# A change to a kernel

A Trainium2 kernel in raw Bass. Each change is traced through the code before it is run; then its result is given, and at the end why.

## The inputs

From the reference program:

~~~python
D_MODEL = 1024
BATCH = 1
SEQ = 512
DEPTH = 2
CHUNK = 64
N_MIXERS = 2
N_A_LAYERS = (DEPTH + 1) // 2
N_B_LAYERS = DEPTH // 2
SGU_CHUNK = 2 * CHUNK
SGU_HALF = D_MODEL
SGU_GROUPS = 16
SGU_GROUP_DIM = SGU_HALF // SGU_GROUPS
RWKV_HEAD_DIM = 64
RWKV_HEADS = D_MODEL // RWKV_HEAD_DIM
DECAY_LORA = 64
AAA_LORA = 64
GATE_LORA = 160
GN_EPS = 64e-5
N_SHIFT_MIX = 6
FFN_DIM = 2816
CONV_WIDTH = 3
RMS_EPS = 1e-6
GRID_W = 64
NORM_EPS = 1e-6
NA_HEADS = 8
NA_HEAD_DIM = 64
NA_WIDTH = NA_HEADS * NA_HEAD_DIM
NA_KH_MAX = 8
NA_KW = 16
SSD_D_INNER = D_MODEL
SSD_HEAD_DIM = 64
SSD_HEADS = SSD_D_INNER // SSD_HEAD_DIM
SSD_GROUPS = 4
SSD_STATE = 128
SSD_CONV = 4
SSD_CHUNK = 128
SSD_CONV_DIM = SSD_D_INNER + 2 * SSD_GROUPS * SSD_STATE
DT_MIN = 0.001
DT_MAX = 0.1
EVEN_SPLITS = [NA_WIDTH, 2 * NA_WIDTH, 3 * NA_WIDTH,
               3 * NA_WIDTH + SSD_D_INNER,
               3 * NA_WIDTH + SSD_D_INNER + SSD_CONV_DIM]
EVEN_MIX_WIDTH = NA_WIDTH + SSD_D_INNER
def setup_inputs(seed=0):
    out = dict(first_inputs(seed))
    for name, value in second_inputs(seed + 1).items():
        if name != "x":
            out[name + "_2"] = value
    return out
def setup_inputs(seed=0):
    import zlib
    import numpy as np
    out = dict(_drawn_inputs(seed))
    spreads = {}
    factors = {'sgu_g_v': 3.076,
     'rwkv_w1': 8.0,
     'rwkv_w2': 8.0,
     'rwkv_a1': 8.0,
     'rwkv_a2': 8.0,
     'rwkv_ln_b': 4.823,
     'na_q_norm_2': 8.0,
     'na_k_norm_2': 8.0,
     'na_rel_bias_2': 8.0,
     'ssd_conv_b_2': 5.096,
     'ssd_D_2': 7.26,
     'ssd_out_norm_2': 3.558,
     'odd_mix_norm_2': 8.0,
     'gqa_q_norm_2': 8.0,
     'gqa_k_norm_2': 8.0,
     'ffn_norm_2': 3.324}
    for name, (base, spread) in spreads.items():
        noise = np.random.default_rng([zlib.crc32(name.encode()), seed]).standard_normal(out[name].shape)
        drawn = base * np.exp(spread * noise) if base else spread * noise
        out[name] = __import__('jax').numpy.asarray(drawn.astype(out[name].dtype))
    for name, factor in factors.items():
        out[name] = (out[name] * factor).astype(out[name].dtype)
    return out
~~~

## The kernel

This version passes the check below. Parts that the changes do not touch are left out, as marked.

~~~python
from contextlib import ExitStack, contextmanager
import numpy as np
import concourse.bass as bass
from concourse import mybir
F32 = mybir.dt.float32
F32R = mybir.dt.float32r
ACT = mybir.ActivationFunctionType
ALU = mybir.AluOpType
AX = mybir.AxisListType.X
P = 128
T = 512
D = 1024
KD = D // P
CH = 128
NCH = T // CH
FFN = 2816
KF = FFN // P
HD = 64
NH = 16
R = 4
# ... lines 21 to 31 left out
def places(parts):
    at, out = 0, {}
# ... lines 34 to 39 left out
def build(nc, dram, out):
    with ExitStack() as whole:
# ... lines 42 to 46 left out
        arena = sbuf("arena", [P, 64, T])
# ... lines 48 to 53 left out
        spare = nc.alloc_sbuf_tensor_at("spare", [P, 4, T], F32, offset=high_at)
# ... lines 55 to 60 left out
        psum = whole.enter_context(nc.psum_tensor("psum", [P, 8, T], F32))
# ... lines 62 to 68 left out
        def phase(*names):
            sems = [nc.alloc_semaphore(f"{n}_{phases[0]}") for n in names]
            phases[0] += 1
            with nc.Block() as block:
                yield block, *sems
            for s in sems:
                nc.gpsimd.sem_clear(s)
                nc.release_semaphore(s)
# ... lines 77 to 95 left out
        def flat(x):
            return x.rearrange("p a t -> p (a t)")
        def span(i, n):
            return flat(arena[:, i:i + n, :])
        ORDER = ["sgu_in", "sgu_out", "up0", "down0", "rwkv_r", "rwkv_k", "rwkv_v", "rwkv_o", "up1", "down1",
# ... lines 101 to 106 left out
        class Stream:
# ... lines 108 to 115 left out
            def place(self, r):
                m, part = divmod(r, len(self.parts))
                k0, nk = self.parts[part]
                return m, k0, nk, part == len(self.parts) - 1
# ... lines 120 to 136 left out
        def load_stream(sp, name):
# ... lines 138 to 145 left out
            at = ORDER.index(name) + 1
# ... lines 147 to 150 left out
        class Inputs:
# ... lines 152 to 159 left out
            def high(self, act):
                for i in range(self.n):
                    if self.gain:
                        act.wait_ge(input_scaled, self.scaled_before + i + 1)
                    nc.scalar.activation(self.parts(i)[0], self.whole_tile(i), ACT.Copy).then_inc(input_high, 1)
# ... lines 165 to 181 left out
        def products(pe, name, rhs, taken, inputs=None):
            st = Stream(name)
            def body(g):
                for r in range(st.body):
# ... lines 186 to 189 left out
                    for k in range(nk):
# ... lines 191 to 199 left out
                        mm = nc.tensor.matmul(psum[:, m, :], ring_low[:, r % R, blk], x_high,
                                              start=False, stop=end)
                    mm.then_inc(unit_done, 1)
            loop(pe, st.groups, body)
        def split_high(act, st, g, r):
# ... lines 205 to 209 left out
            nc.scalar.activation(high_r[:, r % HIGHS, 0:nk * P], ring[:, r % R, 0:nk * P], ACT.Copy).then_inc(unit_high, 1)
# ... lines 211 to 278 left out
        def split_tiles(n, src, parts):
            with phase("high_done", "low_done") as (block, high_done, low_done):
                @block.scalar
                def _(act):
                    for i in range(n):
                        nc.scalar.activation(parts(i)[0], src(i), ACT.Copy).then_inc(high_done, 1)
# ... lines 285 to 290 left out
        def norm(src, dst, n, gather, spread, gain, scale, guard, guard_op, parts=None, squares_ready=False):
            with phase("squared", "summed", "guarded", "rooted", "inverted", "spread_done", "scaled", "high_done",
# ... lines 293 to 298 left out
                def _(act):
# ... lines 300 to 305 left out
                    for i in range(n if parts and not leave else 0):
                        act.wait_ge(scaled, i + 1)
                        nc.scalar.activation(parts(i)[0], rows[:, 2 + i % 2, :], ACT.Copy).then_inc(high_done, 1)
# ... lines 309 to 378 left out
        def copy_on(eng, dst, src):
            if eng == "vector":
                return nc.vector.tensor_copy(dst, src)
            return nc.scalar.activation(dst, src, ACT.Copy)
# ... lines 383 to 400 left out
        def conv_ffn(layer):
# ... lines 402 to 406 left out
            with phase("biased", "conv_mid", "conv_done", "gated", "multiplied", "hidden_high", "hidden_low") as \
# ... lines 408 to 449 left out
        def swiglu(layer):
            inputs = ffn_input(lambda i: col("ffn2_g", layer * KD + i))
            name = f"up{layer + 2}"
            with phase("gated", "multiplied", "taken", "hidden_high", "hidden_low") as \
# ... lines 454 to 465 left out
                def _(act):
                    def read(g, r, done):
# ... lines 468 to 471 left out
                        else:
                            nc.scalar.activation(work[:, r // 2, :], psum[:, r, :], ACT.Copy).then_inc(taken, 2)
# ... lines 474 to 486 left out
        with phase("loaded") as (block, loaded):
# ... lines 488 to 497 left out
        def sgu():
# ... lines 499 to 502 left out
            with phase("taken", "ws_loaded", "masked") as (block, taken, ws_loaded, masked):
# ... lines 504 to 511 left out
                def _(dve):
                    split_and_read(dve, "sgu_in", split_low, inputs=inputs)
                    dve.wait_ge(ws_loaded, 16)
                    nc.vector.tensor_tensor(wcv, wcv, con("le").unsqueeze(1).to_broadcast([P, NH, P]),
                                            ALU.mult).then_inc(masked, 1)
# ... lines 517 to 527 left out
            with phase("mixed", "read") as (block, mixed, read):
# ... lines 529 to 547 left out
        def rwkv():
            XN, XX, MX, RR, KK, VV, WW, AA = (8 * i for i in range(8))
# ... lines 550 to 553 left out
            lw1 = span(RR, 5)[:, 0:8 * 288].rearrange("p (k n) -> p k n", k=KD)
            w2 = span(XN, 2)
            a2 = span(XN + 2, 2)
            with phase("loaded", "shifted") as (block, loaded, shifted):
                @block.sync
                def _(sp):
                    sp.dma_start(span(RR, 5)[:, 0:8 * 288], dram["lora1"]).then_inc(loaded, 16)
# ... lines 561 to 567 left out
            def mix(which, i, to):
                return nc.vector.scalar_tensor_tensor(out=tile_of(arena, i + to), in0=tile_of(arena, i + XX),
# ... lines 570 to 579 left out
            LOW_RANK = ((1, [(0, 64, 0, ACT.Tanh)]), (4, [(64, 64, 1, ACT.Copy)]),
                        (5, [(128, 128, 2, ACT.Sigmoid), (256, 32, 3, ACT.Sigmoid)]))
            with phase("mixed", "mix_used", "kept", "cleared", "first_mixed", "mixed_high", "mixed_low") as \
                    (block, mixed, mix_used, kept, cleared, first_mixed, mixed_high, mixed_low):
                @block.vector
                def _(dve):
                    for n, (which, _) in enumerate(LOW_RANK):
                        for i in range(KD):
# ... lines 588 to 590 left out
                            if n == 0:
                                mix(0, i, AA).then_inc(first_mixed, 1)
                @block.tensor
                def _(pe):
                    for n, (which, parts) in enumerate(LOW_RANK):
                        for k in range(KD):
                            pe.wait_ge(mixed, n * KD + k + 1)
                            for at, m, row, _ in parts:
                                mm = nc.tensor.matmul(psum[0:m, row, :], lw1[:, k, at:at + m], arena[:, MX + k, :],
                                                      start=(k == 0), stop=(k == KD - 1))
                            mm.then_inc(mix_used, 1)
                @block.scalar
                def _(act):
                    for n, (which, parts) in enumerate(LOW_RANK):
                        act.wait_ge(mix_used, (n + 1) * KD)
                        for at, m, row, func in parts:
                            nc.scalar.activation(rows[0:m, row, :], psum[0:m, row, :], func).then_inc(kept, 1)
                @block.gpsimd
                def _(pool):
                    nc.gpsimd.memset(rows[HD:P, 0:2, :], 0.0).then_inc(cleared, 1)
                    pool.wait_ge(cleared, 1)
                    part(pool, VV, AA, first_mixed, mixed_high, mixed_low)
            for name, dst, high, low, ahead in (("rwkv_r", RR, VV, AA, (2, WW, MX)), ("rwkv_k", KK, WW, MX, (3, XN, AA)),
                                                ("rwkv_v", VV, XN, AA, None)):
                with phase("mixed", "mixed_high", "mixed_low", "taken") as (block, mixed, mixed_high, mixed_low, taken):
# ... lines 616 to 619 left out
                    def _(dve):
                        def mix_ahead(g, m, done):
                            which, _, to = ahead
                            mix(which, g * R + m, to).then_inc(mixed, 1)
# ... lines 624 to 628 left out
                    def _(act):
                        def read(g, m, done):
                            done()
                            nc.scalar.activation(tile_of(arena, g * R + (m + dst)), psum[:, m, :], ACT.Copy).then_inc(taken, 1)
# ... lines 633 to 638 left out
            with phase("loaded_w", "loaded_a", "cleared", "summed", "kept") as (block, loaded_w, loaded_a, cleared, summed, kept):
                @block.vector
                def _(dve):
                    for w in (w2, a2):
                        nc.vector.memset(w[HD:P, :], 0.0).then_inc(cleared, 1)
# ... lines 644 to 647 left out
                jobs = [(w2, 0, WW, "w0", m) for m in range(KD)] + [(a2, 1, AA, "a0", m) for m in range(KD)]
                @block.tensor
                def _(pe):
                    for n, (w, row, dst, bias, m) in enumerate(jobs):
                        if m == 0:
                            pe.wait_ge(loaded_a if n else loaded_w, 16)
                            pe.wait_ge(cleared, 2 if n else 1)
# ... lines 655 to 659 left out
                def _(act):
                    for n, (w, row, dst, bias, m) in enumerate(jobs):
# ... lines 662 to 664 left out
            with phase("scaled") as (block, scaled):
                @block.vector
                def _(dve):
                    for i in range(KD):
                        nc.vector.tensor_scalar(arena[:, XN + i, :], arena[:, KK + i, :], col("k_k", i), None,
# ... lines 670 to 677 left out
            with phase("tmp_done", "k_done", "rk_done", "bonus_scaled", "summed", "scanned", "mid_done", "centred", "less") as \
                    (block, tmp_done, k_done, rk_done, bonus_scaled, summed, scanned, mid_done, centred, less):
                @block.vector
                def _(dve):
                    for i in range(KD):
                        if i >= 4:
                            dve.wait_ge(k_done, i - 3)
                        nc.vector.tensor_scalar(work[:, i % 4, :], arena[:, AA + i, :], -1.0, col("k_a", i),
                                                ALU.add, ALU.mult).then_inc(tmp_done, 1)
                        for c in range(NCH):
                            s = slice(c * CH, (c + 1) * CH)
                            nc.vector.tensor_tensor_scan(arena[:, XX + i, s], con("ones"), arena[:, WW + i, s], 0.0,
                                                         ALU.mult, ALU.add).then_inc(scanned, 1)
                        dve.wait_ge(tmp_done, i + 1)
                        nc.vector.scalar_tensor_tensor(out=arena[:, KK + i, :], in0=work[:, i % 4, :], scalar=1.0,
                                                       in1=arena[:, KK + i, :], op0=ALU.add, op1=ALU.mult).then_inc(k_done, 1)
# ... lines 694 to 697 left out
                    nc.vector.tensor_tensor(sums, sums, small[:, 0:32].unsqueeze(2).to_broadcast([P, 32, CH]),
                                            ALU.subtract).then_inc(centred, 1)
                    dve.wait_ge(centred, 1)
                    nc.vector.tensor_tensor(whole_of(WW), whole_of(XX), whole_of(WW), ALU.subtract).then_inc(less, 1)
# ... lines 702 to 704 left out
                def _(pool):
                    for i in range(KD):
                        m = arena[:, MX + i, :]
                        pool.wait_ge(k_done, i + 1)
                        nc.gpsimd.tensor_tensor(m, arena[:, RR + i, :], arena[:, KK + i, :], ALU.mult).then_inc(rk_done, 1)
                @block.scalar
                def _(act):
                    for i in range(KD):
                        act.wait_ge(rk_done, i + 1)
                        nc.scalar.activation(arena[:, MX + i, :], arena[:, MX + i, :], ACT.Copy, scale=col("r_k", i)).then_inc(bonus_scaled, 1)
                @block.tensor
                def _(pe):
                    pe.wait_ge(bonus_scaled, KD)
                    for c in range(NCH):
                        for i in range(KD):
                            mm = nc.tensor.matmul(psum[:, 0, c * NH + 2 * i:c * NH + 2 * i + 2],
                                                  arena[:, MX + i, c * CH:(c + 1) * CH], con("halves", 2),
                                                  start=True, stop=True)
                    mm.then_inc(summed, 1)
            with phase("b_done", "e1", "e2", "e3", "mids", "hats", "ends", "bonus_kept") as \
                    (block, b_done, e1, e2, e3, mids, hats, ends, bonus_kept):
                @block.scalar
                def _(act):
# ... lines 728 to 730 left out
                    nc.scalar.activation(whole_of(WW), whole_of(WW), ACT.Exp, scale=-EXP_HALF).then_inc(e3, 1)
                    nc.scalar.activation(small[:, 96:128], small[:, 0:32], ACT.Exp, scale=-EXP_HALF).then_inc(mids, 1)
                @block.gpsimd
                def _(pool):
                    nc.gpsimd.tensor_tensor(whole_of(AA), whole_of(XN), whole_of(AA), ALU.mult).then_inc(b_done, 1)
                @block.vector
                def _(dve):
                    dve.wait_ge(e1, 1)
                    nc.vector.tensor_tensor(whole_of(RR), whole_of(RR), whole_of(MX), ALU.mult).then_inc(hats, 1)
# ... lines 740 to 742 left out
                    nc.vector.tensor_tensor(whole_of(KK), whole_of(KK), whole_of(XX), ALU.mult).then_inc(hats, 1)
                    dve.wait_ge(e3, 1)
                    nc.vector.scalar_tensor_tensor(out=whole_of(WW), in0=whole_of(WW), scalar=-1.0, in1=whole_of(XN),
                                                   op0=ALU.mult, op1=ALU.mult).then_inc(hats, 1)
                    dve.wait_ge(b_done, 1)
                    nc.vector.tensor_tensor(whole_of(AA), whole_of(AA), whole_of(XX), ALU.mult).then_inc(hats, 1)
                    dve.wait_ge(mids, 1)
                    dve.wait_ge(ends, 1)
                    nc.vector.tensor_tensor(scl[:, :, 0:3], end[:, :, 0:3],
                                            small[:, 96:128].rearrange("p (i c) -> p i c", c=NCH)[:, :, 1:4],
                                            ALU.mult).then_inc(ends, 1)
            vt = whole_of(MX).rearrange("p (c f) -> p c f", c=NCH)
            to_tokens(lambda j: arena[:, VV + j, :], KD, vt)
            yt = whole_of(VV).rearrange("p (c f) -> p c f", c=NCH)
            bufs = []
            for s in (XN, XX):
                w = whole_of(s)
                bufs.append(dict(
                    m=w[:, 0:2048].rearrange("p (k h t) -> p k h t", k=4, h=4),
                    x=w[:, 2048:3072].rearrange("p (k h t) -> p k h t", k=2, h=4),
                    xf=w[:, 2048:3072], lb=w[:, 3072:3584].rearrange("p (h t) -> p h t", h=4),
# ... lines 764 to 770 stand in the diff
            LEVELS, UNITS, LAST = 6, 4 * NCH, 4 * (NCH - 1)
            def per_head(ap):
# ... lines 773 to 782 stand in the diff
                def _(pe):
# ... lines 784 to 798 stand in the diff
                        if 0 < u <= LAST:
                            pe.wait_ge(s_kept, 2 * u)
                        if c < NCH - 1:
                            for w, slot in enumerate((AA, KK)):
                                for i in range(2):
                                    tr = nc.tensor.transpose(psum[:, 5, (2 * w + i) * P:(2 * w + i + 1) * P],
                                                             arena[:, slot + i0 + i, cs], con("ident"))
                            tr.then_inc(bk_turned, 1)
                        pe.wait_ge(masked, 5 * u + 5)
                        if c:
                            pe.wait_ge(s_kept, 2 * (u - 3))
                        for j in range(4):
                            if c and j % 2 == 0:
                                nc.tensor.matmul(psum[:, 6, j * HD:(j + 2) * HD], arena[:, WW + i0 + j // 2, cs],
                                                 state[:, i0 + j // 2, :], start=True, stop=False)
                            mm = nc.tensor.matmul(psum[:, 6, j * HD:(j + 1) * HD], bufs[u % 2]["m"][:, AK, j, :],
                                                  values(u, j), start=(c == 0), stop=(c == 0 or j % 2 == 1))
                        mm.then_inc(z_done, 1)
# ... lines 817 to 819 left out
                    def corrections(u):
                        pe.wait_ge(z_kept, u + 1)
                        pe.wait_ge(xt_added, LEVELS * (u + 1))
                        for j in range(4):
                            mm = nc.tensor.matmul(psum[:, 6, 4 * HD + j * HD:4 * HD + (j + 1) * HD],
                                                  bufs[u % 2]["x"][:, 1, j, :], z[:, j * HD:(j + 1) * HD], start=True, stop=True)
                        mm.then_inc(sa_done, 1)
                    def output(u):
                        c, cs, i0 = place(u)
# ... lines 829 to 831 left out
                        for j in range(4):
                            if c and j % 2 == 0:
                                nc.tensor.matmul(psum[:, 7, j * HD:(j + 2) * HD], arena[:, RR + i0 + j // 2, cs],
                                                 state[:, i0 + j // 2, :], start=True, stop=False)
                            o = psum[:, 7, j * HD:(j + 1) * HD]
                            nc.tensor.matmul(o, bufs[u % 2]["m"][:, RB, j, :], sa[:, j * HD:(j + 1) * HD], start=(c == 0), stop=False)
                            mm = nc.tensor.matmul(o, bufs[u % 2]["m"][:, RK, j, :], values(u, j), start=False,
                                                  stop=(c == 0 or j % 2 == 1))
                        mm.then_inc(y_done, 1)
                    def change(u):
                        if u >= LAST:
                            return
                        pe.wait_ge(bk_kept, u + 1)
                        for i in range(2):
                            o = psum[:, 5, i * P:(i + 1) * P]
                            nc.tensor.matmul(o, bk[:, i * P:(i + 1) * P], sa[:, i * P:(i + 1) * P], start=True, stop=False)
                            mm = nc.tensor.matmul(o, bk[:, (2 + i) * P:(3 + i) * P], values(u, 2 * i, 2), start=False, stop=True)
                        mm.then_inc(s_done, 1)
                    def fill(u, l, late):
                        if u and l < 3:
                            step = {(0, 0): corrections_in, (1, 0): corrections, (2, 0): output, (2, 1): change}.get((l, late))
                            if step:
                                step(u - 1)
                        if u + 1 < UNITS and 3 <= l and not (l == 5 and late):
                            score(u + 1, 2 * (l - 3) + late)
                    for n in range(5):
                        score(0, n)
                    for u in range(UNITS):
                        x = bufs[u % 2]["x"]
                        for l in range(LEVELS):
                            pe.wait_ge(lb_ready, LEVELS * u + l + 1)
                            if l == 0:
                                pe.wait_ge(ones_added, u + 1)
                            else:
                                pe.wait_ge(x_added, 5 * u + l)
                            for j in range(4):
                                mm = nc.tensor.matmul(psum[:, 0, j * P:(j + 1) * P], bufs[u % 2]["lb"][:, j, :],
                                                      x[:, 0, j, :], start=True, stop=True)
                            mm.then_inc(t1_done, 1)
                            fill(u, l, 0)
                            pe.wait_ge(t1_kept, LEVELS * u + l + 1)
                            if u or l:
                                pe.wait_ge(xt_added, LEVELS * u + l)
                            for which in ((1, 2) if l < 5 else (2,)):
                                for j in range(4):
                                    t1, xt = bufs[u % 2]["t1"][:, j, :], x[:, 1, j, :]
                                    lhs, rhs = (xt, t1) if which == 1 else (t1, xt)
                                    mm = nc.tensor.matmul(psum[:, which, j * P:(j + 1) * P], lhs, rhs, start=True, stop=True)
                                mm.then_inc(p_done if which == 1 else pt_done, 1)
                            fill(u, l, 1)
                    for step in (corrections_in, corrections, output):
# ... lines 883 to 899 stand in the diff
                            nc.scalar.activation(bufs[u % 2]["t1f"], psum[:, 0, :], ACT.Copy).then_inc(t1_kept, 1)
# ... lines 901 to 908 stand in the diff
                        kind, job = KINDS[n], 5 * u + n
                        if n == 0 and u >= 2:
                            dve.wait_ge(y_done, u - 1)
# ... lines 912 to 918 stand in the diff
                        nc.vector.tensor_copy(z, psum[:, 6, 0:4 * HD]).then_inc(z_kept, 1)
                    def keep_sa(u):
                        dve.wait_ge(sa_done, u + 1)
                        nc.vector.tensor_copy(sa, psum[:, 6, 4 * HD:8 * HD]).then_inc(sa_kept, 1)
                    def keep_y(u):
                        dve.wait_ge(y_done, u + 1)
                        q = u % 4
                        nc.vector.tensor_copy(yt[:, u // 4, q * 4 * HD:(q + 1) * 4 * HD], psum[:, 7, 0:4 * HD]).then_inc(y_kept, 1)
                    def keep_state(u):
                        if u >= LAST:
                            return
                        c, cs, i0 = place(u)
                        dve.wait_ge(s_done, u + 1)
                        dve.wait_ge(y_done, u + 1)
                        for e in range(2):
                            ps, f = slice(e * HD, (e + 1) * HD), slice(e * HD, (e + 1) * HD)
                            s0 = state[ps, i0:i0 + 2, f]
                            new = psum[ps, 5, 0:2 * P].rearrange("p (i f) -> p i f", i=2)[:, :, f]
                            sc = scl[ps, i0:i0 + 2, c:c + 1].to_broadcast([HD, 2, HD])
# ... lines 938 to 943 left out
                    def fill(u, l, late):
                        if u and l < 3:
                            step = {(0, 0): keep_z, (1, 0): keep_sa, (2, 0): keep_y, (2, 1): keep_state}.get((l, late))
                            if step:
                                step(u - 1)
                        if u + 1 < UNITS and 3 <= l and not (l == 5 and late):
                            mask(u + 1, 2 * (l - 3) + late)
                    for n in range(5):
                        mask(0, n)
                    for u in range(UNITS):
# ... lines 954 to 962 left out
                    for step in (keep_z, keep_sa, keep_y):
                        step(UNITS - 1)
                @block.gpsimd
                def _(pool):
                    def first_blocks(u):
                        b = bufs[u % 2]
                        pool.wait_ge(masked, 5 * u + 1)
                        nc.gpsimd.tensor_tensor(b["x"][:, 1], b["m"][:, AB], per_head(con("levels")), ALU.mult).then_inc(first_inv, 1)
                        pool.wait_ge(first_inv, u + 1)
                        pool.wait_ge(masked, 5 * u + 2)
                        x8 = b["xf"].rearrange("p (h t) -> p h t", h=8)
                        nc.gpsimd.tensor_tensor(x8, x8, con("ident").unsqueeze(1).to_broadcast([P, 8, P]),
                                                ALU.add).then_inc(ones_added, 1)
                    nc.gpsimd.memset(flat(spare[:, :, :]), 0.0).then_inc(cleared, 1)
                    first_blocks(0)
                    for u in range(UNITS):
                        b = bufs[u % 2]
                        for l in range(LEVELS):
                            if l:
                                pool.wait_ge(t1_done, LEVELS * u + l)
                            nc.gpsimd.tensor_tensor(b["lb"], b["m"][:, AB], per_head(con("levels", P, (l + 1) * P)),
                                                    ALU.mult).then_inc(lb_ready, 1)
                        if u + 1 < UNITS:
# ... lines 986 to 989 left out
            with phase("g2_loaded", "mean_sum", "mean_done", "less_mean", "squared", "var_sum", "var_done", "rooted",
# ... lines 991 to 999 left out
                def _(dve):
# ... lines 1001 to 1004 left out
                    nc.vector.tensor_tensor(yw, yw, m2.unsqueeze(2).to_broadcast([P, 64, HD]), ALU.subtract).then_inc(less_mean, 1)
# ... lines 1006 to 1012 left out
                    nc.vector.tensor_tensor(yw, yw, m1.unsqueeze(2).to_broadcast([P, 64, HD]), ALU.mult).then_inc(done, 1)
                @block.gpsimd
                def _(pool):
                    vw = whole_of(MX).rearrange("p (j f) -> p j f", f=HD)
                    nc.gpsimd.tensor_tensor(vw, vw, small[:, 128:192].unsqueeze(2).to_broadcast([P, 64, HD]), ALU.mult).then_inc(done, 1)
# ... lines 1018 to 1023 left out
            def take(eng, j, bank):
                i = j // 2
                if j % 2 == 0:
                    return nc.scalar.activation(arena[:, RR + i, :], bank, ACT.Identity, bias=col("ln_b", i), scale=col("ln_w", i))
                return nc.vector.tensor_copy(arena[:, KK + i, :], bank)
            transposes(2 * KD, lambda j, b: (yt, vt)[j % 2][:, b, (j // 2) * P:(j // 2 + 1) * P], take)
            with phase("summed", "gated", "added") as (block, summed, gated, added):
# ... lines 1031 to 1039 left out
                def _(dve):
                    for m in range(KD):
                        y = arena[:, RR + m, :]
                        nc.vector.tensor_tensor(y, y, arena[:, KK + m, :], ALU.add).then_inc(added, 1)
# ... lines 1044 to 1046 left out
            parts = two_parts(WW, RR)
            add_projection("rwkv_o", parts, Inputs(KD, lambda i: arena[:, RR + i, :], parts))
        def attention(units, sb, pr, pt, bias, before):
# ... lines 1050 to 1052 left out
            with phase("scored", "biased", "maxed", "negated", "expd", "turned", "pt_kept", "pv_done", "inverted",
                       "out_done", "bias_ready", "bias_loaded") as \
                    (block, scored, biased, maxed, negated, expd, turned, pt_kept, pv_done, inverted, out_done,
# ... lines 1056 to 1059 left out
                def _(pe):
                    for i in range(n + 3):
                        if i < n:
                            if i >= 4:
                                pe.wait_ge(biased if bias else expd, i - 3)
                            nc.tensor.matmul(psum[:, i % 4, :], units[i][0], units[i][1], start=True, stop=True).then_inc(scored, 1)
# ... lines 1066 to 1074 left out
                        if i >= 3:
# ... lines 1076 to 1079 left out
                            for b in range(4):
                                mm = nc.tensor.matmul(psum[:, 6 + u % 2, 0:HD], pt[u % 2][:, b * P:(b + 1) * P],
                                                      units[u][2](b), start=(b == 0), stop=(b == 3))
                            mm.then_inc(pv_done, 1)
                @block.scalar
                def _(act):
                    for i in range(n + 1):
# ... lines 1087 to 1096 left out
                        if i >= 1:
# ... lines 1098 to 1101 left out
                            nc.scalar.activation(pt[u % 2], psum[:, 4 + u % 2, :], ACT.Copy).then_inc(pt_kept, 1)
                @block.vector
                def _(dve):
                    def maximum(i):
                        dve.wait_ge(scored, i + 1)
# ... lines 1107 to 1137 left out
        def key_halves(keys, first):
            with phase("zeroed", "copied") as (block, zeroed, copied):
                @block.gpsimd
                def _(pool):
                    for n, (e, t) in enumerate(keys):
                        nc.gpsimd.memset(arena[(1 - e) * HD:(2 - e) * HD, first + n, :], 0.0).then_inc(zeroed, 1)
                @block.vector
                def _(dve):
                    for n, (e, t) in enumerate(keys):
                        ps = slice(e * HD, (e + 1) * HD)
                        nc.vector.tensor_copy(arena[ps, first + n, :], arena[ps, t, :]).then_inc(copied, 1)
        def even_in():
            XN, Q, Z, XS = 0, 8, 20, 28
# ... lines 1151 to 1158 left out
            with phase("taken", "biased", "tap0", "tap1", "tap3", "wdt_loaded", "dt_done", "dt_kept") as \
# ... lines 1160 to 1165 left out
                def _(pe):
                    products(pe, name, two_parts(XN, XNL), taken, inputs)
                    pe.wait_ge(wdt_loaded, 16)
                    for c in range(NCH):
                        for k in range(2 * KD):
                            x = two_parts(XN, XNL)(k % KD)[k // KD]
                            mm = nc.tensor.matmul(psum[:, 4, c * 32:(c + 1) * 32], x[:, c * CH:(c + 1) * CH].bitcast(F32),
                                                  wdt[:, k % KD, :], start=(k == 0), stop=(k == 2 * KD - 1))
                    mm.then_inc(dt_done, 1)
                @block.scalar
                def _(act):
                    def read_copy(g, r, done):
                        done()
                        nc.scalar.activation(tile_of(arena, g * R + (r + Q)), psum[:, r, :], ACT.Copy).then_inc(taken, 1)
# ... lines 1180 to 1188 left out
                def _(dve):
                    def read_conv(g, r, done):
# ... lines 1191 to 1196 left out
                        tap(0, slice(2, T), slice(0, T - 2), tap0)
                        dve.wait_ge(tap0, g * R + (r + 1 - 20))
                        tap(1, slice(1, T), slice(0, T - 1), tap1)
                        dve.wait_ge(tap1, g * R + (r + 1 - 20))
                        tap(3, slice(0, T - 1), slice(1, T), taken)
                    split_and_read(dve, name, split_low, groups=[(None, 0, 5), (read_conv, 5, 9)], inputs=inputs)
                    dve.wait_ge(dt_done, 1)
                    nc.vector.tensor_tensor(rows[:, 3, 0:128].rearrange("p (c h) -> p c h", c=NCH),
                                            psum[:, 4, 0:128].rearrange("p (c h) -> p c h", c=NCH),
                                            col("dt_bias", 0, 32).unsqueeze(1).to_broadcast([P, NCH, 32]),
                                            ALU.add).then_inc(dt_kept, 1)
            U, DT, AC, TM = (rows[:, 3, 128 * a:128 * (a + 1)] for a in range(4))
            with phase("silu_done", "abs_done", "exp_done", "ln_done", "dt_ready", "rate_ready", "decay_ready") as \
# ... lines 1210 to 1221 left out
                def _(dve):
# ... lines 1223 to 1227 left out
                    nc.vector.scalar_tensor_tensor(out=U.rearrange(v, c=NCH), in0=DT.rearrange(v, c=NCH), scalar=-1.0,
                                                   in1=small[:, 0:32].unsqueeze(1).to_broadcast([P, NCH, 32]),
# ... lines 1230 to 1233 left out
            with phase("summed", "totalled", "kept", "doubled", "turned", "picked", "zeroed", "high_done", "low_done", "rest",
# ... lines 1235 to 1238 left out
                def _(pe):
                    for c in range(NCH):
                        for back in range(2):
                            d = slice(c * 32 + back * 16, c * 32 + back * 16 + 16)
                            mm = nc.tensor.matmul(psum[:, 0, d], con("ge") if back else con("le"), U[:, d], start=True, stop=True)
                    mm.then_inc(summed, 1)
# ... lines 1245 to 1264 left out
                def _(act):
                    nc.scalar.activation(SUM_PARTS[64:P], vec[64:P, 0:T], ACT.Copy, scale=0.0).then_inc(zeroed, 1)
                    act.wait_ge(turned, 1)
                    nc.scalar.activation(SUM_PARTS[0:64], psum[0:64, 1, :], ACT.Copy).then_inc(high_done, 1)
# ... lines 1269 to 1273 left out
        def ssd():
            XN, Z, XS, BT, CT, XT = 0, 20, 28, 36, 40, 44
# ... lines 1276 to 1283 left out
            def masked(grp, back):
# ... lines 1285 to 1289 left out
            def heads_of(coef, tile, grp, lo, hi):
                c = coef[:, tile * 32:(tile + 1) * 32].rearrange("p (d h) -> p d h", d=2)
                return c[:, lo:hi, 4 * grp:4 * grp + 4].unsqueeze(3).to_broadcast([P, hi - lo, 4, HD])
# ... lines 1293 to 1296 left out
            UNITS = 32
            with phase("spread_done", "argued", "argued_back", "expd", "weighted", "dtx_done", "source_done", "inside_done", "y_kept",
# ... lines 1299 to 1304 left out
                def _(pe):
# ... lines 1306 to 1311 left out
                    def products_bc(grp):
                        if grp:
                            pe.wait_ge(state_kept, 2 * grp)
                        for i in range(NCH):
                            s = slice(i * P, (i + 1) * P)
                            mm = nc.tensor.matmul(psum[:, 4, s], arena[:, BT + grp, s], arena[:, CT + grp, s], start=True, stop=True)
                        mm.then_inc(bc_done, 1)
# ... lines 1319 to 1322 left out
                    def inside(u):
# ... lines 1324 to 1328 left out
                        for i in range(NCH):
                            mm = nc.tensor.matmul(psum[:, 2 + h % 2, i * HD:(i + 1) * HD], work[:, u % 4, i * P:(i + 1) * P],
                                                  dtx(u)[:, i, :], start=(back == 0 and i == 0), stop=(back == 1 and i == NCH - 1))
                        mm.then_inc(inside_done, 1)
                    def states(grp):
# ... lines 1334 to 1336 left out
                        for k in range(3):
                            if k == 2:
                                pe.wait_ge(first_kept, grp + 1)
                            for back, x in ((0, xt), (1, yt)):
                                i = 3 - k if back else k
                                mm = nc.tensor.matmul(psum[:, 4 + k % 2, back * GW:(back + 1) * GW], b_tokens[:, i * P:(i + 1) * P],
                                                      x[:, i, grp * GW:(grp + 1) * GW], start=True, stop=True)
                            mm.then_inc(state_done, 1)
                    def bring(n):
# ... lines 1346 to 1349 left out
                        for back in range(*directions(j)):
                            mm = nc.tensor.matmul(psum[:, 6 + n % 2, back * GW:(back + 1) * GW], arena[:, CT + grp, j * P:(j + 1) * P],
                                                  state_after[2 - j if back else j - 1][:, back * GW:(back + 1) * GW],
                                                  start=True, stop=True)
                        mm.then_inc(brought, 1)
# ... lines 1355 to 1435 left out
                def _(act):
                    def keep_b(grp):
# ... lines 1438 to 1440 left out
                        nc.scalar.activation(b_tokens, psum[:, 5, :], ACT.Copy).then_inc(b_kept, 1)
                    def keep(h):
                        act.wait_ge(inside_done, 2 * h + 2)
                        act.wait_ge(state_done, 3 * (h // 4 + 1))
                        nc.scalar.activation(yt[:, :, h * HD:(h + 1) * HD], psum[:, 2 + h % 2, 0:4 * HD]
                                             .rearrange("p (c f) -> p c f", c=NCH), ACT.Copy).then_inc(y_kept, 1)
# ... lines 1447 to 1457 left out
                    for u in range(UNITS):
# ... lines 1459 to 1463 left out
                        if u % 8 == 3:
# ... lines 1465 to 1467 left out
                            nc.scalar.activation(state_after[0], psum[:, 4, :], ACT.Copy).then_inc(first_kept, 1)
# ... lines 1469 to 1559 left out
        def gqa():
            XN, Q, K, V, COS, SIN, VT, OT = 0, 8, 16, 18, 20, 21, 22, 24
            inputs = rms_norm(lambda i: resid[:, i, :], None, KD, lambda i: col("odd_g", i), parts=two_parts(XN, OT),
                              squares_ready=True)
            with phase("taken", "rope_loaded") as (block, taken, rope_loaded):
# ... lines 1565 to 1573 left out
                def _(act):
                    def read(g, m, done):
                        done()
                        nc.scalar.activation(tile_of(arena, g * R + (m + Q)), psum[:, m, :], ACT.Copy).then_inc(taken, 1)
# ... lines 1578 to 1747 left out
~~~

## The check

Each version is built for the chip and then run in the instruction-level simulator with its race detector on. The run must end, and the outputs must be finite and agree with the reference within bounds. A version can fail by a data race, a semaphore race, a deadlock, NaN or inf, wrong values, a read of memory that it has not written, or a refusal by the build. The simulator fills memory that was never written with NaN and refuses most reads of bytes that still belong to an earlier tile. The race detector takes semaphore waits and drains, with what follows from them, as order. Queue order serves between TensorE's matmuls and transposes, except in the row-tile case below; on another engine it does not order a compute instruction's write after an earlier compute instruction's read, whatever the distance. It also counts as data races, when nothing orders them, two engines on one PSUM bank and 32-partition quadrant, reads included; two matmuls from different row tiles of one tiling mode into one bank and quadrant; and two Pool instructions in which different Q7 cores both read or both write the same 16 partitions, the cores being counted from each operand's start partition. A wait on an engine's compute instruction covers its earlier compute instructions. Most reads of SBUF or PSUM bytes last written under another tensor's name are refused, padding included.

## Change 1, to the kernel above

~~~diff
--- before.py
+++ after.py
@@ -764,7 +764,6 @@
                     t1=w[:, 3584:4096].rearrange("p (h t) -> p h t", h=4), t1f=w[:, 3584:4096]))
             wf = flat(work[:, :, :])
             bk, z, sa = wf[:, 0:512], wf[:, 512:768], wf[:, 768:1024]
-            padded = flat(spare[:, 0:2, :]).rearrange("p (w i e t) -> p w i e t", w=2, i=2, e=2)
             state = flat(spare[:, 2:4, :]).rearrange("p (i f) -> p i f", i=KD)
             AB, RB, AK, RK = range(4)
             KINDS = (AB, 4, RB, AK, RK)
@@ -773,10 +772,10 @@
                 return ap.unsqueeze(1).to_broadcast([P, 4, P])
             def place(u):
                 return u // 4, slice(u // 4 * CH, (u // 4 + 1) * CH), 2 * (u % 4)
-            with phase("cleared", "padded_done", "scored", "masked", "first_inv", "ones_added", "lb_ready", "t1_done", "t1_kept",
+            with phase("cleared", "scored", "masked", "first_inv", "ones_added", "lb_ready", "t1_done", "t1_kept",
                        "p_done", "pt_done", "x_added", "xt_added", "bk_turned", "bk_kept", "z_done", "z_kept", "sa_done",
                        "sa_kept", "y_done", "y_kept", "s_done", "s_added", "s_kept") as \
-                    (block, cleared, padded_done, scored, masked, first_inv, ones_added, lb_ready, t1_done, t1_kept,
+                    (block, cleared, scored, masked, first_inv, ones_added, lb_ready, t1_done, t1_kept,
                      p_done, pt_done, x_added, xt_added, bk_turned, bk_kept, z_done, z_kept, sa_done,
                      sa_kept, y_done, y_kept, s_done, s_added, s_kept):
                 @block.tensor
@@ -784,15 +783,16 @@
                     def score(u, n):
                         c, cs, i0 = place(u)
                         kind, job = KINDS[n], 5 * u + n
-                        if n == 0:
-                            pe.wait_ge(padded_done, 4 * (u + 1))
                         if job >= 2:
                             pe.wait_ge(masked, job - 1)
                         for j in range(4):
-                            mine = padded[:, 1 if kind in (AK, RK) else 0, j // 2, j % 2, :]
-                            other = arena[:, (RR if kind in (RB, RK) else WW) + i0 + j // 2, cs]
+                            i, e = divmod(j, 2)
+                            ps = slice(e * HD, (e + 1) * HD)
+                            mine = arena[ps, (KK if kind in (AK, RK) else AA) + i0 + i, cs]
+                            other = arena[ps, (RR if kind in (RB, RK) else WW) + i0 + i, cs]
                             lhs, rhs = (other, mine) if kind == 4 else (mine, other)
-                            mm = nc.tensor.matmul(psum[:, 3 + job % 2, j * P:(j + 1) * P], lhs, rhs, start=True, stop=True)
+                            at = (2 * (job % 2) + i) * P
+                            mm = nc.tensor.matmul(psum[:, 3 + e, at:at + P], lhs, rhs, start=True, stop=True)
                         mm.then_inc(scored, 1)
                     def corrections_in(u):
                         c, cs, i0 = place(u)
@@ -883,17 +883,6 @@
                         step(UNITS - 1)
                 @block.scalar
                 def _(act):
-                    def pad(u, e):
-                        c, cs, i0 = place(u)
-                        if u:
-                            act.wait_ge(scored, 5 * u)
-                        ps = slice(e * HD, (e + 1) * HD)
-                        for w, slot in enumerate((AA, KK)):
-                            nc.scalar.activation(padded[ps, w, :, e, :], arena[ps, slot + i0:slot + i0 + 2, cs],
-                                                 ACT.Copy).then_inc(padded_done, 1)
-                    act.wait_ge(cleared, 1)
-                    pad(0, 0)
-                    pad(0, 1)
                     for u in range(UNITS):
                         for l in range(LEVELS):
                             act.wait_ge(t1_done, LEVELS * u + l + 1)
@@ -901,8 +890,6 @@
                             if l == 0 and 0 < u <= LAST:
                                 act.wait_ge(bk_turned, u)
                                 nc.scalar.activation(bk, psum[:, 5, :], ACT.Copy).then_inc(bk_kept, 1)
-                            if l in (1, 2) and u + 1 < UNITS:
-                                pad(u + 1, l - 1)
                 @block.vector
                 def _(dve):
                     def mask(u, n):
@@ -912,7 +899,10 @@
                         dve.wait_ge(scored, job + 1)
                         by = con("pair_low") if kind == 4 else con("lt") if kind in (AB, AK) else con("le")
                         to = bufs[u % 2]["x"][:, 0] if kind == 4 else bufs[u % 2]["m"][:, kind]
-                        nc.vector.tensor_tensor(to, psum[:, 3 + job % 2, :].rearrange("p (h t) -> p h t", h=4), per_head(by),
+                        at = job % 2 * 2 * P
+                        nc.vector.tensor_tensor(to.rearrange("p (i e) t -> p e i t", e=2),
+                                                psum[:, 3:5, at:at + 2 * P].rearrange("p e (i t) -> p e i t", t=P),
+                                                by.unsqueeze(1).unsqueeze(1).to_broadcast([P, 2, 2, P]),
                                                 ALU.mult).then_inc(masked, 1)
                     def keep_z(u):
                         dve.wait_ge(z_done, u + 1)
~~~

### Trace

1. Hunks in order.
 - Hunk 1 drops the `padded` view of `spare[:, 0:2]`; `state` on `spare[:, 2:4]` stays.
 - Hunk 2 drops the semaphore `padded_done` from the phase's names and unpacking.
 - Hunk 3 alters `score`. The `padded_done` wait goes. `mine` and `other` become 64-partition slices of `arena` (slots AA, KK, RR, WW). The output moves from bank `3 + job % 2`, columns `j * P`, to bank `3 + e`, columns `(2 * (job % 2) + i) * P`.
 - Hunks 4 and 5 remove `pad`, its calls, and ScalarE's waits on `cleared` and on `scored`.
 - Hunk 6 makes `mask` read `psum[:, 3:5, at:at + 2 * P]` with `at = job % 2 * 2 * P`, with output and mask viewed as `p e i t`.

2. Names. The two name lists of hunk 2 both lose exactly `padded_done`, in the same place, so the unpacking still lines up. In the printed lines, `padded` was used only in `score` and `pad`, and both uses are gone.

3. Are the matmul operands legal and of the right meaning? For j=0: i=0, e=0, `ps` = 0:64. For j=1: i=0, e=1, `ps` = 64:128. For j=3: i=1, e=1. `lhs` and `rhs` are both [64, 128] from the same start partition, 0 or 64, which are valid row positions. The old operand held zeros in the other half's rows, so contracting 64 rows gives the same sums. Kind 4 swaps the two sides as before. The output is [128, 128] fp32, 512 bytes inside one bank. Values close.

4. Do two row tiles meet in one bank? e=0 always writes bank 3 and e=1 always bank 4, within a job and across jobs. So the rule against two row tiles in one bank and quadrant is respected: the bank is picked by row tile. The other printed PE outputs of this phase are in banks 0, 1, 2, 5, 6 and 7. This suspicion closes on `psum[:, 3 + e, at:at + P]`.

5. Does `mask` read what `score` wrote? For job 0, `at` = 0: bank 3 columns 0:256 hold heads 0 and 2, bank 4 columns 0:256 heads 1 and 3. The view `p e (i t)` gives index (e, i). The output view `p (i e) t -> p e i t` sends (e, i) to head 2i + e. That is the right head. For job 1, `at` = 256, and `score` writes (2 + i) * 128 = 256 and 384. The columns agree. Each operand is a partition dimension and three free dimensions of [2, 2, 128]; one tensor input comes from PSUM and `by` from SBUF.

6. What went with the `cleared` wait? The memset of `spare` is Pool's first instruction, and `state` shares it. Pool then runs `first_blocks(0)`, which increments `ones_added`. PE runs `pe.wait_ge(ones_added, u + 1)` at u=0, l=0, before `change(0)`, and a wait on that later Pool instruction covers the earlier memset. `keep_state(0)` waits on `s_done`, which `change(0)` raises. So DVE's first touch of `state` after that wait is still ordered behind the memset; lines 938 to 943 are left out and nothing rests on them.

7. What went with `padded_done`? It ordered PE behind ScalarE's copies of AA and KK. PE now reads those slots directly. They were written in the earlier phase with `hats`, and `bk_turned`'s transposes already read the same slots in this phase. The printed SBUF writes of this phase go to the buffers in XN and XX, `yt` in VV, `work` and `spare` with `state` in it, not to AA, KK, RR or WW. No new overwrite is seen.

8. Now the banks between engines. Before the change, job 0 was in bank 3 and job 1 in bank 4, so PE could write one bank while DVE read the other. After it, every job uses both banks, and job parity chooses only the column half. Does anything hold job n+1's matmuls off while `mask` reads job n?
 - The only wait left in `score` is `if job >= 2: pe.wait_ge(masked, job - 1)`.
 - Job 0, `score(0, 0)`: no wait. It writes banks 3 and 4, columns 0:256, and raises `scored` to 1.
 - Job 1, `score(0, 1)`: 1 is below 2, so no wait. It writes banks 3 and 4, columns 256:512.
 - DVE, `mask(0, 0)`: `n == 0 and u >= 2` is false; then `dve.wait_ge(scored, 1)` is met by job 0 alone. It reads banks 3 and 4, columns 0:256, on all 128 partitions.
 The DVE wait does not cover job 1, and job 1 waits for no DVE instruction. The `tensor_tensor` read and job 1's matmul writes are unordered in both banks, all four quadrants.

9. Do disjoint columns save it? The Trainium skill's PSUM page says a TensorE write and a VectorE read on one bank and quadrant collide even at disjoint columns of the bank. The check counts that pair as a race as well. Columns do not help.

10. A later trip. Job 2, `score(0, 2)`, waits `masked >= 1`, which orders it after `mask(0, 0)`. `mask(0, 1)` waits `scored >= 2` and reads columns 256:512 of both banks, while job 2 may write columns 0:256 of both. Again unordered. In the middle, at u=5, `score(6, 0)` is job 30 and waits `masked >= 29`, meaning jobs 0 to 28 are masked; `mask` of job 29 may still be reading banks 3 and 4. At the last, u+1=15, n=4 is job 79 with wait 78, so job 78's mask is left open by that wait. Some later pairs may gain order from other waits around `fill`, but job 0 against job 1 has none: the first five scores are issued before any other PE work.

11. Could something else come first? The removed waits form no new cycle: `score` waits only on `masked` of two jobs before, and `mask` on its own job's `scored` and, at n = 0 from u = 2 on, on an older `y_done`. No semaphore gains a second incrementing engine, so `scored` and `masked` stay single-producer. The build has nothing printed to refuse: operand sizes match, and the 64-row slices start at 0 and 64.

12. Weighing. The values and layout work out, and the row tiles are kept apart by bank, but this spends both banks on every job and loses the double buffering between engines. The waits kept are sized for buffers in separate banks. The missing order between `mask(0, 0)` and `score(0, 1)` is present from the first trip on every schedule, since no semaphore joins them. The forecast is a data race reported on PSUM banks 3 and 4 between TensorE and VectorE.

Verdict before the run: it fails with a data race (chance of passing: 4 in 100).

### Result

The version failed with a data race.

~~~text
PsumBankConflict: PSUM bank conflict (core 0): DVE READ(psum) and the earlier PE WRITE(psum) both use PSUM bank 3, partitions 0-31, and nothing orders them: the earlier instruction is PE instruction #2969 and engine DVE is only synchronized with PE instructions through #2966.
Prior Instruction I-5000 :  PE Matmult out=[dt.float32@psum_set+1920:[[4096, 128], [1, 128]]] in=[dt.float32@arena_set+29184:[[32768, 64], [1, 128]], dt.float32@arena_set+25088:[[32768, 64], [1, 128]]] start_tensor_calc=True stop_tensor_calc=True tile_size=(64, 128) tile_position=(0, 0) 
Current Instruction I-7599 : DVE TensorTensor wait:S[scored_23]>=1 out=[dt.float32@arena_set:[[32768, 128], [128, 2], [256, 2], [1, 128]]] in=[dt.float32@psum_set+1536:[[4096, 128], [512, 2], [1, 256]], dt.float32@const_set+256:[[3430, 128], [0, 2], [0, 2], [1, 128]]] op=AluOpType.mult  update:S[masked_23]++1
~~~

## Trying a fix

Step 8 found it: PE #2969, at offset 1920 = 3 * 512 + 384, is job 1's j=2 matmul; DVE's `scored_23` >= 1 covers only job 0, through #2966. `score` must wait for the immediately preceding `mask`, since both jobs share banks 3 and 4.

~~~diff
--- before.py
+++ after.py
@@ -784,6 +784,6 @@
                         c, cs, i0 = place(u)
                         kind, job = KINDS[n], 5 * u + n
-                        if job >= 2:
-                            pe.wait_ge(masked, job - 1)
+                        if job:
+                            pe.wait_ge(masked, job)
                         for j in range(4):
                             i, e = divmod(j, 2)
~~~

Job n's matmuls now follow the masks of jobs 0 to n-1, and the next job waits for mask n, so banks 3 and 4 alternate strictly between PE and DVE. The new risk is a deadlock: PE waits one mask sooner. Both engines' `fill` functions use the same slots, and a mask needs only its own score and an older `y_done`; lines 954 to 962 likely add no later PE dependency. Passing is likely. Chance of passing: 90 in 100.

The patched version passed the check.

The run bears out the cause and the forecast: no deadlock, and the outputs, which rest on the 64-row products, agree with the reference; the patched version was not run on a chip. The patch cures the fault and keeps the whole change. It gives up the overlap of one job's matmuls with the previous job's `mask`. The forecast's deadlock argument guessed at lines 954 to 962, as its "likely" says; the passing run shows that no deadlock came of it.

## Why change 1 failed

The deciding rule is the check's on one PSUM bank and 32-partition quadrant. The Trainium skill's PSUM page says a TensorE write against a VectorE read there collides even at disjoint columns, raising an error and corrupting reads, so a chip is exposed too (not run). Before the change `psum[:, 3 + job % 2, ...]` gave consecutive jobs different banks, so a wait on the mask two jobs back was enough.

The trace in hindsight. The forecast of the trace was right. Step 8 decided it, and step 9 ruled out disjoint columns.

Step 10 is false in its middle trip: "`mask` of job 29 may still be reading banks 3 and 4". `mask(5, 4)` belongs to `fill(4, 5, 0)`. Before `score(6, 0)`, PE runs `corrections(4)` with `pe.wait_ge(z_kept, u + 1)`, that is 5, raised by DVE's `keep_z(4)` at `fill(5, 0, 0)`, after that mask. The DVE loop that calls `fill` is left out, so this assumes it calls it in order.

The failing run settled that the build accepts the 64-row slices and the four-level views. The passing run of the patched version, which leaves those lines alone, bears out the values of steps 3 and 5.

To carry over. When a change spreads one job's PSUM output over banks that formerly alternated between jobs, recheck by bank and quadrant, not by column, that waits order every other engine's access against the next job's matmuls there, starting with the first jobs that skip the wait.
